# A change to a kernel

A Trainium2 kernel in raw Bass. Each change is traced through the code before it is run; then its result is given, and at the end why.

## The inputs

From the reference program:

~~~python
D_MODEL = 1024
BATCH = 1
SEQ = 512
DEPTH = 2
DEC_BATCH = 8
DEC_SEQ = 8
PAST_LEN = 4096
PAGE_SIZE = 128
CONV_WIDTH = 512
CONV_K = 3
RET_HEADS = 4
RET_DK = 128
RET_DV = 256
RET_QK_WIDTH = RET_HEADS * RET_DK
RET_V_WIDTH = RET_HEADS * RET_DV
RET_CHUNK = 128
MEM_LEN = 256
MEM_HEADS = 4
MEM_HEAD_DIM = 128
MEM_WIDTH = MEM_HEADS * MEM_HEAD_DIM
N_BRANCH = 3
D_FF = 4 * D_MODEL
ROPE_BASE = 10000.0
LN_EPS = 1e-5
GN_EPS = 1e-6
DEEPNORM_ALPHA = (2 * DEPTH) ** 0.25
DEEPNORM_BETA = (8 * DEPTH) ** -0.25
SPLITS = (CONV_WIDTH, CONV_WIDTH, CONV_WIDTH, RET_QK_WIDTH, RET_QK_WIDTH,
          RET_V_WIDTH, RET_V_WIDTH, MEM_WIDTH, N_BRANCH * D_MODEL)
IN_WIDTH = sum(SPLITS)
kernel_name = "hybrid_conv_retention_memory_deepnorm_step"
_drawn_inputs = setup_inputs
def setup_inputs(seed: int = 0) -> dict:
    key = jax.random.key(seed)
    ks = jax.random.split(key, 24)
    f32 = jnp.float32
    nrm = lambda k, shape, scale: jax.random.normal(k, shape, f32) * scale
    return {
        "x_prompt": nrm(ks[0], (BATCH, SEQ, D_MODEL), 1.0),
        "x_sample": nrm(ks[1], (DEC_BATCH, DEC_SEQ, D_MODEL), 1.0),
        "cache_mem_k": nrm(ks[2], (DEPTH, DEC_BATCH, MEM_LEN, MEM_HEADS, MEM_HEAD_DIM), 1.0),
        "cache_mem_v": nrm(ks[3], (DEPTH, DEC_BATCH, MEM_LEN, MEM_HEADS, MEM_HEAD_DIM), 1.0),
        "state_conv": nrm(ks[4], (DEPTH, DEC_BATCH, CONV_K - 1, CONV_WIDTH), 1.0),
        "state_ret": nrm(ks[5], (DEPTH, DEC_BATCH, RET_HEADS, RET_DK, RET_DV), RET_DK ** -0.5),
        "mem_prompt": nrm(ks[6], (BATCH, MEM_LEN, D_MODEL), 1.0),
        "w_in": nrm(ks[7], (DEPTH, D_MODEL, IN_WIDTH), D_MODEL ** -0.5),
        "b_gate": nrm(ks[8], (DEPTH, N_BRANCH * D_MODEL), 0.02),
        "conv_w": nrm(ks[9], (DEPTH, CONV_K, CONV_WIDTH), CONV_K ** -0.5),
        "ret_gn_g": 1.0 + nrm(ks[10], (DEPTH, RET_V_WIDTH), 0.02),
        "w_conv_out": nrm(ks[11], (DEPTH, CONV_WIDTH, D_MODEL), CONV_WIDTH ** -0.5),
        "w_ret_out": nrm(ks[12], (DEPTH, RET_V_WIDTH, D_MODEL), RET_V_WIDTH ** -0.5),
        "w_mem_out": nrm(ks[13], (DEPTH, MEM_WIDTH, D_MODEL), MEM_WIDTH ** -0.5),
        "w_out": nrm(ks[14], (DEPTH, D_MODEL, D_MODEL), DEEPNORM_BETA * D_MODEL ** -0.5),
        "w_mem_kv": nrm(ks[15], (DEPTH, D_MODEL, 2 * MEM_WIDTH), D_MODEL ** -0.5),
        "ln1_g": 1.0 + nrm(ks[16], (DEPTH, D_MODEL), 0.02),
        "ln1_b": nrm(ks[17], (DEPTH, D_MODEL), 0.02),
        "w_up": nrm(ks[18], (DEPTH, D_MODEL, D_FF), D_MODEL ** -0.5),
        "w_down": nrm(ks[19], (DEPTH, D_FF, D_MODEL), DEEPNORM_BETA * D_FF ** -0.5),
        "ln2_g": 1.0 + nrm(ks[20], (DEPTH, D_MODEL), 0.02),
        "ln2_b": nrm(ks[21], (DEPTH, D_MODEL), 0.02),
    }
def setup_inputs(seed=0):
    import zlib
    import numpy as np
    out = dict(_drawn_inputs(seed))
    spreads = {}
    factors = {'b_gate': 8.0, 'ret_gn_g': 8.0}
    for name, (base, spread) in spreads.items():
        noise = np.random.default_rng([zlib.crc32(name.encode()), seed]).standard_normal(out[name].shape)
        drawn = base * np.exp(spread * noise) if base else spread * noise
        out[name] = __import__('jax').numpy.asarray(drawn.astype(out[name].dtype))
    for name, factor in factors.items():
        out[name] = (out[name] * factor).astype(out[name].dtype)
    return out
~~~

## The kernel

This version passes the check below. Parts that the changes do not touch are left out, as marked.

~~~python
import numpy as np
import concourse.bass as bass
from concourse import mybir
F32 = mybir.dt.float32
F32R = mybir.dt.float32r
ALU = mybir.AluOpType
ACT = mybir.ActivationFunctionType
AX = mybir.AxisListType
DEPTH = 2
D = 1024
SEQ, NB, TS = 512, 8, 8
NS = NB * TS
N = NS + SEQ
HALF = N // 2
P = 128
KT = D // P
# ... lines 17 to 19 left out
ALPHA = (2 * DEPTH) ** 0.25
LN_EPS, GN_EPS = 1e-5, 1e-6
ATT_SCALE = P ** -0.5
RET_SCALE = DK ** -0.5
LOG_G = [float(np.log1p(-np.exp2(-5.0 - h))) for h in range(H)]
G_CHUNK = [float(np.exp(CHUNK * g)) for g in LOG_G]
G_TS = [float(np.exp(TS * g)) for g in LOG_G]
PAD = NB * (TS + 2) + SEQ + 2
C_CB, C_CC, C_CH, C_RQ, C_MQ, C_GATE = 0, 512, 1024, 1536, 4608, 5120
T_RQK, T_RV, T_RG, T_RO, T_KV, T_MQ, T_CC, T_CH, T_CB = 0, 8, 16, 24, 40, 48, 52, 56, 60
T_AM, T_WO, T_FF, TILES = 64, 96, 104, 168
STATE_RING = 6
GRP = NB // 2
# ... lines 33 to 38 stand in the diff
K_SIN = K_COS + N
K_DMP = K_SIN + N
K_DMS = K_DMP + H * P
K_QDP = K_DMS + H * NS
K_QDS = K_QDP + H * P
K_KDP = K_QDS + H * NS
K_KDS = K_KDP + H
K_ID = K_KDS + H * GRP
K_MEAN = K_ID + P
K_ALL = K_MEAN + P
# ... lines 49 to 72 left out
def layers(nc, xT, memT, kT_cache, v_cache, conv_state, ret_state, w_in, w_conv_out, w_ret_out,
           w_mem_out, w_out, w_mem_kv, w_up, w_down, vectors, table,
# ... lines 75 to 83 left out
    stage = place("stage", [P, 2, KT, 2 * P], F32)
    w_hi = place("w_hi", [P, RING, PIECE], F32R)
    w_lo = place("w_lo", [P, RING, PIECE], F32R)
# ... lines 87 to 93 left out
    rot4 = place("rot4", [P, 4, 2, HALF], F32, a_bhi)
# ... lines 95 to 102 left out
    S = place("S", [P, H, DV], F32, a_r + 8192)
# ... lines 104 to 140 left out
    relu4 = c_at("relu4", [P, 4, HALF], F32, 0)
    y = c_at("y", [P, KT, N], F32, 2 * N)
    shift = c_at("shift", [P, N], F32, 9728)
    racc, dacc, sqacc, var = (place(n, [P, N], F32, a_g + 4 * N * i)
                              for i, n in enumerate(("racc", "dacc", "sqacc", "var")))
    sq = place("sq", [P, 2, N], F32, a_g + 20 * N)
    table_sb = place("table_sb", [P, K_ALL], F32)
# ... lines 148 to 163 left out
    ident = table_sb[:, K_ID:K_ID + P]
    per_d = table_sb[:, K_MEAN:K_MEAN + P]
    def const3(first, a, b, p=P):
        return table_sb[0:p, first:first + a * b].rearrange("p (a b) -> p a b", a=a)
# ... lines 168 to 177 left out
    qb = nc.alloc_psum_tensor("qb", [P, 4, 512], F32)
    def pair(par):
        return gp[:, 2 * par:2 * par + 2, 0:HALF]
    COLS = (slice(0, HALF), slice(HALF, N))
    def halves(ap):
        return ap.rearrange("p (a b) -> p a b", a=2)
    sem = nc.alloc_semaphore
    split_done = sem("split_done")
    tile_done = sem("tile_done")
    pair_free = [sem(f"pair_free{i}") for i in range(2)]
    stage_full = [sem(f"stage_full{i}") for i in range(2)]
    hi_done = sem("hi_done")
    split_begun = sem("split_begun")
    side_full = [sem(f"side_full{i}") for i in range(4)]
# ... lines 192 to 198 stand in the diff
    oT_ready = sem("oT_ready")
    kv_full = [sem(f"kv_full{i}") for i in range(KV_RING)]
    kv_used = sem("kv_used")
    x_ready = [sem(f"x_ready{h}") for h in range(2)]
    half_done = sem("half_done")
    rot_a, rot_a_done = sem("rot_a"), sem("rot_a_done")
    relu_a, hidden_a = sem("relu_a"), sem("hidden_a")
    added_a = sem("added_a")
# ... lines 207 to 243 left out
    block_cm = nc.Block()
    block = block_cm.__enter__()
    @block.sync
    def _(sp):
        def load(l, t, half, src):
            sp.wait_ge(split_done, l * TILES + t + 2)
            rows = src.shape[0] * src.shape[1] // P
            sp.dma_start(stage[:, half, 0:rows, :], src.rearrange("l (k p) c -> p (l k) c", p=P)).then_inc(stage_full[half], 16)
# ... lines 252 to 280 stand in the diff
                sp.wait_ge(y_ready[h], k + 1)
                sp.dma_start(yT[k * P:(k + 1) * P, COLS[h]], y[:, k, COLS[h]]).then_inc(y_out, 16)
        sp.wait_ge(y_out, 32 * KT)
        sp.wait_ge(km_out, 32 * DEPTH)
        sp.wait_ge(st_out, 16 * DEPTH)
        sp.wait_ge(tail_out, 16 * DEPTH)
        for i in range(STATE_RING):
            sp.wait_ge(s_out_done[i], 16 * state_loads(i) * DEPTH)
    @block.gpsimd
    def _(pool):
        pool.sem_inc(split_done, RING)
        def split_four(l, first, rows=(KT, KT)):
            n = l * TILES + first
            for s in range(RING):
                pool.wait_ge(tile_done, n + s + 1)
                if s % 2 == 0:
                    pool.wait_ge(stage_full[s // 2], l * (TILES * 4) + first * 4 + 16)
                pool.sem_inc(split_begun, 1)
                nk = rows[s // 2]
                raw = stage[:, s // 2, 0:nk, (s % 2) * P:(s % 2 + 1) * P]
                hi, lo = (w[:, s, 0:nk * P].rearrange("p (k c) -> p k c", k=nk) for w in (w_hi, w_lo))
                nc.gpsimd.tensor_scalar(hi, raw, 1.0, 1.0, ALU.mult, ALU.mult).then_inc(hi_done, 1)
                pool.wait_ge(hi_done, n + s + 1)
                for k in range(0, nk, 2):
                    ins = nc.gpsimd.tensor_tensor(lo[:, k:k + 2, :], raw[:, k:k + 2, :],
                                                  hi[:, k:k + 2, :].bitcast(F32), ALU.subtract)
                ins.then_inc(split_done, 1)
        def layer(l, last):
            with pool.Fori(0, T_AM // RING - 1) as it:
                split_four(l, it * RING + RING)
            with pool.Fori(0, (T_WO - T_AM) // RING) as it:
# ... lines 312 to 321 stand in the diff
        pe.sem_inc(tile_done, RING)
        def product(l, t, half_t, i, hi, lo, nk=KT, wait_k=None, within=None):
            pe.wait_ge(split_done, l * TILES + t + 1 + RING)
            pe.wait_ge(pair_free[i % 2], l * (TILES // 2) + half_t + 1)
            n, last = 0, None
            for k in range(nk):
                if wait_k is not None:
                    wait_k(k)
                for w, x in ((w_hi, hi), (w_hi, lo), (w_lo, hi)):
                    for half in range(2):
                        last = mm(gp[:, 2 * (i % 2) + half, 0:HALF], w[:, i % 4, k * P:(k + 1) * P],
# ... lines 333 to 337 left out
        def half_product(l, t, part):
            i = t % 2
            if part == 0:
                pe.wait_ge(split_done, l * TILES + t + 1 + RING)
                pe.wait_ge(pair_free[i], l * (TILES // 2) + t // 2 + 1)
            for k in range(part * KT // 2, (part + 1) * KT // 2):
                for n, (w, x) in enumerate(((w_hi, x_hi), (w_hi, x_lo), (w_lo, x_hi))):
                    for half in range(2):
                        last = mm(gp[:, 2 * i + half, 0:HALF], w[:, t % 4, k * P:(k + 1) * P],
                                  x[:, k, half * HALF:(half + 1) * HALF], start=(k == n == 0),
                                  stop=(k == KT - 1 and n == 2))
            if part == 1:
                last.then_inc(tile_done, 1)
        def half_rows(j, half, hi, lo, ks):
            for k in ks:
                for n, (w, x) in enumerate(((w_hi, hi), (w_hi, lo), (w_lo, hi))):
                    last = mm(gp[:, j, 0:HALF], w[:, j, k * P:(k + 1) * P], x(k, half), start=(k == n == 0),
                              stop=(k == KT - 1 and n == 2))
            return last
        def may_start_a(l, t, j):
# ... lines 358 to 363 stand in the diff
                pe.wait_ge(x_ready[0], x_count(l, t) + k + 1)
                for j in range(2):
                    last = half_rows(j, 0, *X, [k])
                    if k == KT - 1:
                        last.then_inc(half_done, 1)
                if k == KT // 2 - 1:
                    ks_between()
            for j in (2, 3):
                may_start_a(l, t, j)
                half_rows(j, 0, *X, range(KT)).then_inc(half_done, 1)
        def four_b(l, t, bank_free):
            for j in range(2):
                pe.wait_ge(bank_free, l * 4 + j + 1)
            for k in range(KT):
                pe.wait_ge(x_ready[1], x_count(l, t) + k + 1)
                for j in range(2):
                    last = half_rows(j, 1, *X, [k])
                    if k == KT - 1:
                        last.then_inc(tile_done, 1)
            for j in (2, 3):
                pe.wait_ge(bank_free, l * 4 + j + 1)
                half_rows(j, 1, *X, range(KT)).then_inc(tile_done, 1)
        def x_count(l, t):
            return l * 16 + (8 if t >= T_FF else 0)
        def closing_four(l, t, x, hi, lo):
            for j in range(4):
                may_start_a(l, t, j)
                half_rows(j, 0, hi, lo, range(KT)).then_inc(half_done, 1)
            for j in range(4):
                pe.wait_ge(added_a, l * 8 + 4 * x + j + 1)
                last = half_rows(j, 1, hi, lo, range(KT // 2))
                if j == 0:
                    norm_stats(l, x, 0)
                last = half_rows(j, 1, hi, lo, range(KT // 2, KT))
                last.then_inc(tile_done, 1)
        def tiles_of(buf, first=None):
            def get(k, half):
                if first is None:
                    return buf[:, k, half * HALF:(half + 1) * HALF]
                return buf[:, bass.ds(first + k, 1), half * HALF:(half + 1) * HALF].rearrange("p a b -> p (a b)")
            return get
        X = (tiles_of(x_hi), tiles_of(x_lo))
# ... lines 406 to 411 left out
        def average(bank, rows, start=True, stop=True):
            last = f32(qb[:, bank, 0:HALF], per_d, rows, start=start, stop=stop)
            if stop:
                last.then_inc(side_full[bank], 1)
        def norm_shift(l, x):
            pe.wait_ge(shift_sum, l * 2 + x + 1)
            for h in range(2):
                take(l, h, ("shift", x))
                average(h, racc[:, COLS[h]])
        def norm_stats(l, x, h):
            n, cols = l * 2 + x, COLS[h]
# ... lines 423 to 430 left out
            else:
                pe.wait_ge(pair_free[1], l * (TILES // 2) + (T_FF, TILES)[x] // 2 + 1)
# ... lines 433 to 439 left out
        for l in range(DEPTH):
            four_a(l, T_RQK, ks_between=lambda: norm_stats(l - 1, 1, 1) if l else None)
            four_b(l, T_RQK, rot_a)
            for i in range(4, 8):
                product(l, T_RQK + i, (T_RQK + i) // 2, i, *X)
            with pe.Fori(0, 2) as j:
                for i in (0, 2):
                    pe.wait_ge(split_done, l * TILES + j * 4 + T_RV + i + 2 + RING)
                    for t in (1, 2, 3, 4, 0):
                        first = 0 if t == 0 else NS + (t - 1) * P
                        if t == 1:
                            pe.wait_ge(pair_free[0], l * (TILES // 2) + j * 2 + (T_RV + i) // 2 + 1)
                        elif t == 0:
                            pe.wait_ge(pair_free[1], l * (TILES // 2) + j * 2 + (T_RV + i) // 2 + 1)
# ... lines 454 to 530 left out
            def sample_states(step, hp):
# ... lines 532 to 536 left out
                for h in (2 * hp, 2 * hp + 1):
                    for g in range(2):
                        rows = slice(g * GT, (g + 1) * GT)
# ... lines 540 to 549 left out
            pe.wait_ge(table_in, 16)
# ... lines 551 to 610 left out
            for i in range(4):
                t = T_KV + i
                pe.wait_ge(split_done, l * TILES + t + 1 + RING)
                pe.wait_ge(pair_free[i % 2], l * (TILES // 2) + t // 2 + 1)
# ... lines 615 to 621 left out
            for i in (0, 2):
                t = T_KV + 4 + i
                pe.wait_ge(split_done, l * TILES + t + 2 + RING)
                for m in range(2):
                    pe.wait_ge(pair_free[m], l * (TILES // 2) + t // 2 + 1)
# ... lines 627 to 756 left out
            def mlp(g, first=False, last=False):
# ... lines 758 to 760 left out
                for i in range(4 * first, 8):
                    product(l, g * 16 + T_FF + i, g * 8 + (T_FF + i) // 2, i, *X)
# ... lines 763 to 765 left out
                            within=(lambda: norm_shift(l, 1)) if last and i == SHIFT_TILES else None)
                if last:
                    closing_four(l, TILES - 4, 1, *B)
            mlp(0, first=True)
            with pe.Fori(1, 3) as g:
                mlp(g)
            mlp(3, last=True)
            if l == DEPTH - 1:
                norm_stats(l, 1, 1)
# ... lines 775 to 784 stand in the diff
            tile_is_done(act, l, t)
            ins = act_fn(halves(gate[:, i, :]), pair(i % 2), ACT.Sigmoid, bias=vcol(V_BG + br * KT + tile))
            free_pair(ins, i)
        for l in range(DEPTH):
            def turn(l, j, src, dst):
                act_fn(dst[:, 0], src(slice(0, P)), ACT.Copy)
                act_fn(dst[0:64, 1], src(slice(64, P)), ACT.Copy)
                return act_fn(dst[64:P, 1], src(slice(0, 64)), ACT.Copy)
            def rot_first_half(l, j):
                act.wait_ge(half_done, l * 16 + j + 1)
                act.wait_ge(rot_done, l * 8 + 2)
                turn(l, j, lambda p: gp[p, j, 0:HALF], rot4[:, j]).then_inc(rot_a, 1)
# ... lines 797 to 799 left out
            act.wait_ge(x_ready[1], l * 16 + 8)
# ... lines 801 to 803 left out
            for j in range(4):
                tile_is_done(act, l, T_RQK + j)
                act.wait_ge(rot_a_done, l * 4 + j + 1)
                turn(l, j, lambda p: gp[p, j, 0:HALF], rot4[:, j]).then_inc(rot_in, 1)
                act.wait_ge(rot_in, l * 8 + j + 1)
                act.sem_inc(pair_free[j // 2], 1)
            for i in range(4, 8):
                tile_is_done(act, l, T_RQK + i)
                act.wait_ge(rot_done, l * 8 + i + 1)
                turn(l, i, lambda p: gp[p, 2 * (i % 2):2 * (i % 2) + 2, 0:HALF],
                     rot[:, i % 2].rearrange("p c (a b) -> p c a b", a=2)).then_inc(rot_in, 1)
                act.wait_ge(rot_in, l * 8 + i + 1)
                act.sem_inc(pair_free[i % 2], 1)
# ... lines 817 to 822 left out
            for i in range(4):
                cols = slice(i * 2 * P, (i + 1) * 2 * P)
                act.wait_ge(values_done, l * 4 + i + 1)
                act_fn(v[:, 1:5, cols], gp[:, 0:2, :].rearrange("p a (b c) -> p (a b) c", b=2), ACT.Copy).then_inc(v_ready, 1)
                act.wait_ge(v_ready, l * 8 + 2 * i + 1)
                act.sem_inc(pair_free[0], 1)
                tile_is_done(act, l, T_RV + 2 * i + 1)
                act_fn(v[:, 0, cols], gp[:, 2, 0:2 * P], ACT.Copy).then_inc(v_ready, 1)
                act.wait_ge(v_ready, l * 8 + 2 * i + 2)
                act.sem_inc(pair_free[1], 1)
            def sigmoid(i):
                tile_is_done(act, l, T_RG + i)
                if i >= 2:
                    act.wait_ge(pair_free[i % 2], l * (TILES // 2) + (T_RG + i - 2) // 2 + 2)
                act_fn(halves(tmp[:, i % 2, :]), pair(i % 2), ACT.Sigmoid).then_inc(sig_in, 1)
            def root(c, n):
                act.wait_ge(var_in, l * 5 + c + 1)
                act_fn(sd[:, 0:n], ve[:, 0:n], ACT.Sqrt).then_inc(std_in, 1)
            act.wait_ge(vec_in, l * 16 + 16)
            act.wait_ge(rot_done, l * 8 + 8 + 2)
            def turned(c):
                for bank in (2, 3):
                    filled(act, l, bank, ("ot", c))
                    act_fn(oT[:, 4 * (bank - 2):4 * (bank - 1), NS + c * P:NS + (c + 1) * P],
                           qb[:, bank, :].rearrange("p (a b) -> p a b", a=4), ACT.Copy).then_inc(oT_ready, 1)
                    act.wait_ge(oT_ready, l * 8 + 2 * c + bank - 1)
                    act.sem_inc(side_free[bank], 1)
# ... lines 850 to 895 left out
            for i in range(4):
                if i == 0:
                    act.wait_ge(pair_free[1], l * (TILES // 2) + (T_RO + 7) // 2 + 2)
                gate_tile(l, T_RO + 8 + i, i, 1, 4 + i)
            for i in range(4):
                tile_is_done(act, l, T_KV + i)
                act_fn(km[:, i, :], gp[:, 2 * (i % 2), 0:ML], ACT.Copy).then_inc(km_ready, 1)
                act.wait_ge(km_ready, l * 8 + i + 1)
                act.sem_inc(pair_free[i % 2], 1)
            for i in (0, 2):
                tile_is_done(act, l, T_KV + 5 + i)
                for m in range(2):
                    act_fn(vm[:, m, i * P:(i + 2) * P], gp[:, 2 * m, 0:2 * P], ACT.Copy).then_inc(km_ready, 1)
                    act.wait_ge(km_ready, l * 8 + 4 + i + m + 1)
                    act.sem_inc(pair_free[m], 1)
            act.dma_start(kT_new[bass.ds(l, 1), :, :, :].rearrange("l p h m -> (l p) h m"), km[:, :, :]).then_inc(km_out, 16)
            act.dma_start(v_new[bass.ds(l, 1), :, :].rearrange("l (m p) c -> p (l m) c", p=P), vm[:, :, :]).then_inc(km_out, 16)
            for t0, buf, s in ((T_MQ, mq, mq_ready), (T_CC, cc, cc_in)):
                for i in range(4):
                    tile_is_done(act, l, t0 + i)
                    act_fn(halves(buf[:, i, :]), pair(i % 2), ACT.Copy).then_inc(s, 1)
                    act.wait_ge(s, l * 4 + i + 1)
                    act.sem_inc(pair_free[i % 2], 1)
# ... lines 919 to 921 left out
            def cache_in(i):
                src = (kT_cache[bass.ds(l, 1), i, :, :].rearrange("l p c -> (l p) c") if i < NB else
                       v_cache[bass.ds(l, 1), i - NB, :, :].rearrange("l (m p) c -> p (l m) c", p=P))
                dst = kv_slot(i) if i < NB else kv_slot(i).rearrange("p (m c) -> p m c", m=2)
                act.dma_start(dst, src).then_inc(kv_full[i % KV_RING], 16)
# ... lines 927 to 935 left out
            def conv_gate(n):
                t = T_AM + 4 * (n // 2) + n % 2
                if n >= 4:
                    act.wait_ge(pair_free[n % 2], l * (TILES // 2) + (t - 8 + 2) // 2 + 2)
# ... lines 940 to 950 left out
            def transposed(h):
                b0 = 2 * (h % 2)
                for m in range(2):
# ... lines 954 to 956 left out
                    act_fn(pT[:, m, :], qb[:, b0 + m, :], ACT.Copy).then_inc(side_free[b0 + m], 1)
# ... lines 958 to 977 left out
            for g in range(2):
                ins = act_fn(pr_s[:, g, :], qb[:, 3, g * ML:(g + 1) * ML], ACT.Exp, bias=nb[:, 0, g:g + 1],
                             scale=ATT_SCALE, accum_out=rs[:, 0, g:g + 1])
# ... lines 981 to 986 left out
            act_fn(ov[:, :], qb[:, 1, 0:2 * P], ACT.Copy).then_inc(side_free[1], 1)
# ... lines 988 to 991 left out
            for m in range(KT):
                if m == 0:
                    act.wait_ge(m_ready, l * 8 + 8)
                act_fn(r[:, m, :], x_hi[:, m, :].bitcast(F32), ACT.Copy, scale=ALPHA).then_inc(scaled_in, 1)
            def norm(x, start_next):
                n = l * 2 + x
                last = l == DEPTH - 1 and x == 1
# ... lines 999 to 1001 left out
                act_fn(halves(shift[:, :]), qb[:, 0:2, 0:HALF], ACT.Copy, scale=KT / SHIFT_TILES).then_inc(shift_in, 1)
                act.wait_ge(shift_in, n + 1)
                for bank in (0, 1):
                    act.sem_inc(side_free[bank], 1)
                for k in range(4):
# ... lines 1007 to 1009 left out
                    act_fn(sq[:, k % 2, :], r[:, k, :], ACT.Square).then_inc(sq_ready, 1)
                def square(h, k):
                    if h == 0:
                        act.wait_ge(added_a, n * 4 + k - 4 + 1)
                    else:
                        act.wait_ge(pair_free[(k - 4) // 2],
# ... lines 1016 to 1020 left out
                    act_fn(sq[:, k % 2, COLS[h]], r[:, k, COLS[h]], ACT.Square).then_inc(half_sq[h], 1)
                def mean_square(h):
                    filled(act, l, h, ("mean", x))
                    act_fn(shift[:, COLS[h]], qb[:, h, 0:HALF], ACT.Square).then_inc(mean_sq_in, 1)
                def root_of(h):
                    act.wait_ge(lvar_in, n * 2 + h + 1)
                    act_fn(var[:, COLS[h]], var[:, COLS[h]], ACT.Sqrt).then_inc(lstd_in, 1)
                def high(h, k):
                    act.wait_ge(y1_ready[h], n * 8 + k + 1)
                    if last:
                        act_fn(y[:, k, COLS[h]], r[:, k, COLS[h]], ACT.Identity, bias=vcol(b + k)).then_inc(y_ready[h], 1)
                    else:
                        act_fn(x_hi[:, k, COLS[h]], r[:, k, COLS[h]], ACT.Identity, bias=vcol(b + k)).then_inc(xh_in[h], 1)
                for k in range(4, 7):
                    square(0, k)
                act_fn(warm[:, :], per_d[:, 0:1], ACT.Sqrt)
                square(0, 7)
                mean_square(0)
                root_of(0)
                square(1, 4)
                high(0, 0)
                square(1, 5)
                high(0, 1)
                square(1, 6)
# ... lines 1045 to 1054 stand in the diff
                    high(1, k)
                start_next(2)
                for k in range(3, 5):
                    high(1, k)
                start_next(3)
                for k in range(5, KT):
                    high(1, k)
            def relu_first_half(j):
                act.wait_ge(half_done, l * 16 + 8 + j + 1)
                act.wait_ge(hid_ready, l * 32 + 2)
                act_fn(relu4[:, j, :], gp[:, j, 0:HALF], ACT.Relu).then_inc(relu_a, 1)
            act_fn(lb1_scaled[:, :], vec[:, V_LB1:V_LB1 + KT], ACT.Copy, scale=ALPHA).then_inc(lb1_in, 1)
            norm(0, relu_first_half)
            def residual(k):
                if k == 0:
                    act.wait_ge(lb1_in, l + 1)
                for h in range(2):
                    act.wait_ge(x_ready[h], l * 16 + 8 + k + 1)
                act_fn(r[:, k, :], r[:, k, :], ACT.Identity, bias=lb1_scaled[:, k:k + 1], scale=ALPHA).then_inc(r_ready, 1)
            def relu_tile(g, i):
                tile_is_done(act, l, g * 16 + T_FF + i)
                act.wait_ge(hid_ready, l * 32 + g * 8 + i + 1)
                act_fn(halves(relu[:, i % 2, :]), pair(i % 2), ACT.Relu).then_inc(relu_in, 1)
                act.wait_ge(relu_in, l * 32 + g * 8 + i + 1)
                act.sem_inc(pair_free[i % 2], 1)
            for j in range(4):
                tile_is_done(act, l, T_FF + j)
                act.wait_ge(hidden_a, l * 4 + j + 1)
                act_fn(relu4[:, j, :], gp[:, j, 0:HALF], ACT.Relu).then_inc(relu_in, 1)
                act.wait_ge(relu_in, l * 32 + j + 1)
                act.sem_inc(pair_free[j // 2], 1)
# ... lines 1086 to 1089 left out
            with act.Fori(1, 4) as g:
                for i in range(8):
                    relu_tile(g, i)
            norm(1, (lambda j: rot_first_half(l + 1, j)) if l < DEPTH - 1 else (lambda j: None))
    @block.vector
    def _(dve):
# ... lines 1096 to 1100 left out
            dve.wait_ge(dve_step, steps[0])
        def split(hi, lo, x):
            link(vec_.tensor_copy(hi, x))
            return vec_.tensor_tensor(lo, x, hi.bitcast(F32), ALU.subtract)
        for i in range(2):
            dve.sem_inc(pair_free[i], 1)
        for i in range(4):
            dve.sem_inc(side_free[i], 1)
        dve.sem_inc(rot_done, 2)
# ... lines 1110 to 1118 stand in the diff
            dve.sem_clear(dve_step)
            steps[0] = 0
            def rotate(dst, pair_of, cols):
                link(vec_.tensor_tensor(pair_of[:, 0], pair_of[:, 0], table_sb[:, K_COS + cols.start:K_COS + cols.stop],
                                        ALU.mult))
                link(vec_.tensor_tensor(pair_of[:, 1], pair_of[:, 1], table_sb[:, K_SIN + cols.start:K_SIN + cols.stop],
                                        ALU.mult))
                return vec_.tensor_tensor(dst[:, cols], pair_of[:, 0], pair_of[:, 1], ALU.add)
            for j in range(4):
                dve.wait_ge(rot_a, l * 4 + j + 1)
                rotate(qT[:, j], rot4[:, j], COLS[0]).then_inc(rot_a_done, 1)
            for j in range(4):
                dve.wait_ge(rot_in, l * 8 + j + 1)
                rotate(qT[:, j], rot4[:, j], COLS[1]).then_inc(rot_done, 1)
            for i in range(4, 8):
                dve.wait_ge(rot_in, l * 8 + i + 1)
                rotate(kT[:, i - 4], rot[:, i % 2], slice(0, N)).then_inc(rot_done, 1)
            def swish(i):
                dve.wait_ge(sig_in, l * 8 + i + 1)
                vec_.scalar_tensor_tensor(halves(sil[:, i, :]), pair(i % 2), vcol(V_GN + i), halves(tmp[:, i % 2, :]),
                                          ALU.mult, ALU.mult).then_inc(pair_free[i % 2], 1)
# ... lines 1140 to 1150 left out
            def group_norm(c, groups):
# ... lines 1152 to 1154 left out
                for h in range(groups):
                    ins = vec_.tensor_scalar(on[:, h, :], qb[:, 2 + h // 2, (h % 2) * DV:(h % 2 + 1) * DV],
                                             mv[:, h, 0:1], rstd[:, h:h + 1], ALU.subtract, ALU.mult)
                    if h % 2:
                        ins.then_inc(side_free[2 + h // 2], 1)
            def decays(c):
                cols = slice(NS + c * P, NS + (c + 1) * P)
                link(vec_.tensor_tensor(qd[:, :, :], qT[:, :, cols], const3(K_QDP, H, P), ALU.mult))
                filled(dve, l, 0, ("sc", c))
                vec_.tensor_tensor(sc[:, :, :], qb[:, 0, :].rearrange("p (a b) -> p a b", a=H),
                                   const3(K_DMP, H, P), ALU.mult).then_inc(side_free[0], 1)
# ... lines 1166 to 1176 left out
            def gated(k):
# ... lines 1178 to 1182 left out
                vec_.tensor_tensor(b_lo[:, k, NS:N], t, b_hi[:, k, NS:N].bitcast(F32), ALU.subtract).then_inc(b_ready, 1)
            def masked_queries():
                link(vec_.memset(q_of[:, :, :, :], 0.0))
                for b in range(NB):
                    cols, own = slice(b * TS, (b + 1) * TS), slice(b % GRP * TS, (b % GRP + 1) * TS)
# ... lines 1188 to 1201 left out
                vec_.tensor_tensor(dst[0:NS, :].rearrange("p (a b) -> p a b", a=H), keys.rearrange("p (a b) -> p a b", a=H),
                                   const3(K_KDS + step * H, H, 1, NS).to_broadcast([NS, H, P]), ALU.mult).then_inc(knb_ready, 1)
            def new_state(step, hp):
                for g in range(2):
                    filled(dve, l, g, ("kvs", 2 * step + hp))
                    for h in (2 * hp, 2 * hp + 1):
                        s = s_in(2 * step + g)[:, h, :]
                        ins = vec_.scalar_tensor_tensor(s, s, G_TS[h], qb[:, g, (h % 2) * DV:(h % 2 + 1) * DV],
                                                        ALU.mult, ALU.add)
# ... lines 1211 to 1216 stand in the diff
            group_norm(0, H)
            decays(1)
            swish(0)
            swish(1)
            spread(1, H)
            state(1)
            group_norm(1, H)
            decays(2)
# ... lines 1225 to 1263 left out
            for g in range(2):
                cols = slice(g * GT, (g + 1) * GT)
# ... lines 1266 to 1275 left out
            for j in range(2):
                for i in range(4):
                    tile_is_done(dve, l, T_RO + 8 * j + 4 + i)
                    vec_.tensor_tensor(halves(r[:, 4 * j + i, :]), pair(i % 2), halves(gate[:, i, :]),
                                       ALU.mult).then_inc(pair_free[i % 2], 1)
            dve.wait_ge(hist_in, l * 16 + 16)
            for i in range(4):
# ... lines 1283 to 1293 left out
                link(vec_.tensor_tensor(upr[:, 2:2 + HALF - NS], gp[:, b0, NS:HALF], c3[:, NS:HALF], ALU.mult))
                vec_.tensor_tensor(upr[:, 2 + HALF - NS:2 + SEQ], gp[:, b0 + 1, 0:HALF], c3[:, HALF:N],
                                   ALU.mult).then_inc(pair_free[i % 2], 1)
                dve.wait_ge(pair_free[i % 2], l * (TILES // 2) + (T_CH + i) // 2 + 2)
                link(vec_.tensor_copy(tail[:, i, 0:2 * NB].rearrange("p (b t) -> p b t", b=NB), us[:, :, TS:TS + 2]))
                link(vec_.tensor_copy(tail[:, i, 2 * NB:2 * NB + 2], upr[:, SEQ:SEQ + 2]))
                for w in range(3):
                    wc = vcol(V_CONV + 4 * w + i)
                    for dst, src in ((c3[:, 0:NS].rearrange("p (b t) -> p b t", b=NB), us[:, :, w:w + TS]),
                                     (c3[:, NS:N], upr[:, w:w + SEQ])):
                        if w == 0:
                            ins = vec_.tensor_scalar(dst, src, wc, None, ALU.mult)
                        else:
                            ins = vec_.scalar_tensor_tensor(dst, src, wc, dst, ALU.mult, ALU.add)
                    link(ins)
            for i in range(4):
                tile_is_done(dve, l, T_CB + i)
                vec_.tensor_tensor(halves(cc[:, i, :]), pair(i % 2), halves(cc[:, i, :]), ALU.mult).then_inc(pair_free[i % 2], 1)
                dve.wait_ge(pair_free[i % 2], l * (TILES // 2) + (T_CB + i) // 2 + 2)
                split(b_hi[:, i, :], b_lo[:, i, :], cc[:, i, :]).then_inc(z_ready, 1)
            def maxima(n, view, rows):
                link(vec_.reduce_max(mx[:, n % 2, 0:rows], view, axis=AX.X))
                vec_.tensor_scalar(nb[:, n % 2, 0:rows], mx[:, n % 2, 0:rows], -ATT_SCALE, None, ALU.mult).then_inc(nb_ready, 1)
# ... lines 1317 to 1331 left out
            def head_out(h):
# ... lines 1333 to 1335 left out
                vec_.tensor_tensor(b_lo[:, 4 + h, NS:N], qb[:, b0, :], b_hi[:, 4 + h, NS:N].bitcast(F32),
                                   ALU.subtract).then_inc(side_free[b0], 1)
            def branch_out(br, n):
                t, m, i = T_AM + 16 * br + 4 * (n // 2) + 2 + n % 2, n, n % 4
                tile_is_done(dve, l, t)
                vec_.tensor_tensor(halves(tmp[:, i % 2, :]), pair(i % 2), halves(gate[:, i, :]),
                                   ALU.mult).then_inc(pair_free[i % 2], 1)
                dve.wait_ge(pair_free[i % 2], l * (TILES // 2) + t // 2 + 2)
# ... lines 1344 to 1387 left out
            vec_.tensor_tensor(o_lo, o4, o_hi.bitcast(F32), ALU.subtract).then_inc(side_free[0], 1)
            for n in range(KT):
                branch_out(1, n)
            def norm(x, ahead):
# ... lines 1392 to 1395 left out
                def add(m):
                    tile_is_done(dve, l, t0 + m)
                    vec_.tensor_tensor(halves(r[:, m, :]), halves(r[:, m, :]), pair(m % 2),
                                       ALU.add).then_inc(pair_free[m % 2], 1)
                    dve.wait_ge(pair_free[m % 2], l * (TILES // 2) + (t0 + m) // 2 + 2)
# ... lines 1401 to 1409 left out
                def add_half(h, k):
                    j = k - 4
                    half = vec_.tensor_tensor
                    if h == 0:
                        dve.wait_ge(half_done, l * 16 + 4 + 8 * x + j + 1)
                        half(r[:, k, COLS[0]], r[:, k, COLS[0]], gp[:, j, 0:HALF], ALU.add).then_inc(added_a, 1)
                        dve.wait_ge(added_a, n * 4 + j + 1)
                    else:
                        tile_is_done(dve, l, t0 + k)
                        half(r[:, k, COLS[1]], r[:, k, COLS[1]], gp[:, j, 0:HALF], ALU.add).then_inc(pair_free[j // 2], 1)
                        dve.wait_ge(pair_free[j // 2], l * (TILES // 2) + (t0 + 4) // 2 + 1 + j % 2 + 1)
# ... lines 1421 to 1426 left out
                def half_square(h, k):
                    dve.wait_ge(half_sq[h], n * 4 + k - 4 + 1)
                    vec_.tensor_tensor(sqacc[:, COLS[h]], sqacc[:, COLS[h]], sq[:, k % 2, COLS[h]],
                                       ALU.add).then_inc(half_sq_added[h], 1)
                    dve.wait_ge(half_sq_added[h], n * 3 + k - 4 + 1)
                def variance(h):
                    dve.wait_ge(mean_sq_in, n * 2 + h + 1)
                    filled(dve, l, 2 + h, ("sq", x))
                    vec_.scalar_tensor_tensor(var[:, COLS[h]], qb[:, 2 + h, 0:HALF], LN_EPS, shift[:, COLS[h]],
                                              ALU.add, ALU.subtract).then_inc(lvar_in, 1)
                def inverse(h):
                    dve.wait_ge(lstd_in, n * 2 + h + 1)
                    link(vec_.reciprocal(qb[:, 2 + h, 0:HALF], var[:, COLS[h]]))
                def centre(h, k):
                    link(vec_.tensor_tensor(r[:, k, COLS[h]], r[:, k, COLS[h]], qb[:, h, 0:HALF], ALU.subtract))
                def scale(h, k):
                    vec_.scalar_tensor_tensor(r[:, k, COLS[h]], r[:, k, COLS[h]], vcol(g + k), qb[:, 2 + h, 0:HALF],
                                              ALU.mult, ALU.mult).then_inc(y1_ready[h], 1)
                def low(h, k):
                    if not last:
                        dve.wait_ge(xh_in[h], n * 8 + k + 1)
                        vec_.scalar_tensor_tensor(x_lo[:, k, COLS[h]], r[:, k, COLS[h]], vcol(b + k),
                                                  x_hi[:, k, COLS[h]].bitcast(F32), ALU.add,
                                                  ALU.subtract).then_inc(x_ready[h], 1)
                def normal(h, k):
                    if k + 1 < KT:
                        centre(h, k + 1)
                    scale(h, k)
                    if k:
                        low(h, k - 1)
                def finished(h):
                    low(h, KT - 1)
                    dve.wait_ge(y1_ready[h], n * 8 + 8)
                    for bank in (h, 2 + h):
                        dve.sem_inc(side_free[bank], 1)
# ... lines 1462 to 1467 left out
                vec_.tensor_tensor(racc[:, :], r[:, 0, :], r[:, 1, :], ALU.add).then_inc(shift_sum, 1)
# ... lines 1469 to 1474 left out
                link(vec_.scalar_tensor_tensor(dacc[:, :], shift[:, :], -float(SHIFT_TILES), racc[:, :], ALU.mult, ALU.add))
# ... lines 1476 to 1478 left out
                dve.sem_inc(d_ready, 1)
# ... lines 1480 to 1484 left out
                dve.sem_inc(d_ready, 1)
# ... lines 1486 to 1500 left out
                variance(0)
                add_half(1, 4)
                half_sums(1, 4)
                inverse(0)
                centre(0, 0)
                normal(0, 0)
                add_half(1, 5)
                half_square(1, 4)
                half_sums(1, 5)
                normal(0, 1)
                add_half(1, 6)
                half_square(1, 5)
                half_sums(1, 6)
                normal(0, 2)
# ... lines 1515 to 1520 stand in the diff
                variance(1)
                inverse(1)
                centre(1, 0)
                for k in range(KT):
                    normal(1, k)
                finished(1)
            def merged_ahead(m):
                dve.wait_ge(scaled_in, l * 8 + m + 1)
# ... lines 1529 to 1531 left out
            def group(g, first_step, first=False, last=False):
# ... lines 1533 to 1537 left out
                def hidden(i, t, cols):
                    glink(vec_.tensor_tensor(t, t, t, ALU.mult))
                    glink(vec_.tensor_copy(b_hi[:, i, cols], t))
                    return vec_.tensor_tensor(b_lo[:, i, cols], t, b_hi[:, i, cols].bitcast(F32), ALU.subtract)
                if first:
                    for j in range(4):
                        dve.wait_ge(relu_a, l * 4 + j + 1)
                        hidden(j, relu4[:, j, :], COLS[0]).then_inc(hidden_a, 1)
                    for j in range(4):
                        dve.wait_ge(relu_in, l * 32 + j + 1)
                        hidden(j, relu4[:, j, :], COLS[1]).then_inc(hid_ready, 1)
                for i in range(4 * first, 8):
                    dve.wait_ge(relu_in, l * 32 + g * 8 + i + 1)
                    hidden(i, relu[:, i % 2, :], slice(0, N)).then_inc(hid_ready, 1)
                if first:
                    dve.wait_ge(r_ready, l * 8 + 8)
                if not last:
                    for m in range(KT):
                        tile_is_done(dve, l, g * 16 + T_FF + 8 + m)
                        vec_.tensor_tensor(halves(r[:, m, :]), halves(r[:, m, :]), pair(m % 2),
                                           ALU.add).then_inc(pair_free[m % 2], 1)
                return n[0]
            base = steps[0] + group(0, steps[0], first=True)
            with dve.Fori(1, 3) as g:
# ... lines 1562 to 1566 left out
            if l < DEPTH - 1:
                for h in range(2):
                    dve.wait_ge(x_ready[h], l * 16 + 24)
# ... lines 1570 to 1574 left out
def shape_table():
    t = np.zeros((P, K_ALL), np.float32)
# ... lines 1577 to 1584 left out
    t[:, K_DMP:K_DMP + H * P] = keep.reshape(P, -1)
# ... lines 1586 to 1597 left out
def kernel(**inputs):
# ... lines 1599 to 1602 left out
    def columns(x):
        return x.reshape(DEPTH, -1, P).transpose(0, 2, 1)
    ins = {
        "xT": c(np.concatenate([a["x_sample"].reshape(NS, D), a["x_prompt"].reshape(SEQ, D)]).T),
        "memT": c(a["mem_prompt"].reshape(ML, D).T),
        "kT_cache": c(a["cache_mem_k"].transpose(0, 1, 4, 3, 2).reshape(DEPTH, NB, P, H * ML)),
        "v_cache": c(a["cache_mem_v"].reshape(DEPTH, NB, ML, CW)),
        "conv_state": c(a["state_conv"].reshape(DEPTH, NB, 2, 4, P).transpose(0, 4, 3, 1, 2).reshape(DEPTH, P, 64)),
# ... lines 1611 to 1613 left out
        ins[w] = c(a[w])
# ... lines 1615 to 1633 left out
~~~

## The check

Each version is built for the chip and then run in the instruction-level simulator with its race detector on. The run must end, and the outputs must be finite and agree with the reference within bounds. A version can fail by a data race, a semaphore race, a deadlock, NaN or inf, wrong values, a read of memory that it has not written, or a refusal by the build. The simulator fills memory that was never written with NaN and refuses most reads of bytes that still belong to an earlier tile.

## Change 1, to the kernel above

~~~diff
--- before.py
+++ after.py
@@ -33,6 +33,7 @@
 GT = GRP * TS
 KV_RING = 5
 SHIFT_TILES = 2
+LAST_BY_POOL = 3
 RING = 4
 PIECE = KT * P
 K_COS = 0
@@ -192,7 +193,11 @@
     side_free = [sem(f"side_free{i}") for i in range(4)]
     dve_step = sem("dve_step")
     table_in, vec_in, hist_in, mem_in = (sem(n) for n in ("table_in", "vec_in", "hist_in", "mem_in"))
-    x_in = [[sem(f"x_in{h}_{k}") for k in range(KT)] for h in range(2)]
+    x_in = [[sem(f"x_in{h}_{p}") for p in range(KT // 2)] for h in range(2)]
+    rope_in = sem("rope_in")
+    first_in = [sem(f"first_in{q}") for q in range(KT)]
+    first_hi, first_split = sem("first_hi"), sem("first_split")
+    last_mean_in, last_centred = sem("last_mean_in"), sem("last_centred")
     s_in_full = [sem(f"s_in_full{i}") for i in range(STATE_RING)]
     s_out_done = [sem(f"s_out_done{i}") for i in range(STATE_RING)]
     values_done = sem("values_done")
@@ -252,29 +257,42 @@
         def four(l, t, w, col, rows=slice(0, D)):
             for i in range(2):
                 load(l, t + 2 * i, i, w[bass.ds(l, 1), rows, bass.ds(col + i * 2 * P, 2 * P)])
-        with sp.Fori(0, DEPTH) as l:
-            with sp.Fori(0, 6) as j:
+        def x_pair(h, p):
+            rows = slice(2 * p * P, (2 * p + 2) * P)
+            return dict(out=r[:, 2 * p:2 * p + 2, COLS[h]], in_=xT[rows, COLS[h]].rearrange("(k p) c -> p k c", p=P))
+        for q in range(KT):
+            rows = slice(q % 4 * 2 * P, (q % 4 + 1) * 2 * P)
+            src = w_in[0:1, rows, C_RQ + q // 4 * 2 * P:C_RQ + (q // 4 + 1) * 2 * P]
+            sp.dma_start(stage[:, q // 4, q % 4 * 2:q % 4 * 2 + 2, :],
+                         src.rearrange("l (k p) c -> p (l k) c", p=P)).then_inc(first_in[q], 16)
+        for p in range(KT // 2):
+            sp.dma_start(**x_pair(1, p)).then_inc(x_in[1][p], 16)
+        sp.dma_start(table_sb[:, 0:K_DMP], table[:, 0:K_DMP]).then_inc(rope_in, 16)
+        four(0, 4 + T_RQK, w_in, 512 + C_RQ)
+        sp.dma_start(table_sb[:, K_DMP:K_ALL], table[:, K_DMP:K_ALL]).then_inc(table_in, 16)
+        for l in range(DEPTH):
+            for j in range(2 if l == 0 else 0, 6):
                 four(l, j * 4 + T_RQK, w_in, j * 512 + C_RQ)
-            with sp.Fori(0, 2) as j:
+            for j in range(2):
                 four(l, j * 8 + T_RO, w_in, j * 512 + C_GATE + D)
                 four(l, j * 8 + T_RO + 4, w_ret_out, j * 512)
-            with sp.Fori(0, 2) as j:
+            for j in range(2):
                 four(l, j * 4 + T_KV, w_mem_kv, j * 512)
             four(l, T_MQ, w_in, C_MQ)
             four(l, T_CC, w_in, C_CC)
-            with sp.Fori(0, 2) as j:
+            for j in range(2):
                 four(l, j * 4 + T_CH, w_in, j * (C_CB - C_CH) + C_CH)
             for br, w in ((0, w_conv_out), (1, w_mem_out)):
-                with sp.Fori(0, 4) as j:
+                for j in range(4):
                     load(l, j * 4 + T_AM + 16 * br, 0,
                          w_in[bass.ds(l, 1), :, bass.ds(j * 2 * P + C_GATE + 2 * D * br, 2 * P)])
                     load(l, j * 4 + T_AM + 16 * br + 2, 1, w[bass.ds(l, 1), :, bass.ds(j * 2 * P, 2 * P)])
-            with sp.Fori(0, 2) as j:
+            for j in range(2):
                 four(l, j * 4 + T_WO, w_out, j * 512)
-            with sp.Fori(0, 4) as g:
-                with sp.Fori(0, 2) as j:
+            for g in range(4):
+                for j in range(2):
                     four(l, g * 16 + j * 4 + T_FF, w_up, g * D + j * 512)
-                with sp.Fori(0, 2) as j:
+                for j in range(2):
                     four(l, g * 16 + j * 4 + T_FF + 8, w_down, j * 512, bass.ds(g * D, D))
         for h in range(2):
             for k in range(KT):
@@ -312,10 +330,25 @@
                 split_four(l, it * RING + T_AM, rows=(KT, KT // 2))
             with pool.Fori(0, (TILES - T_WO) // RING + 1 - last) as it:
                 split_four(l, it * RING + T_WO)
-        split_four(0, 0)
+        for q in range(KT):
+            pool.wait_ge(first_hi, q + 1)
+            for k in (q % 4 * 2, q % 4 * 2 + 1):
+                hi, lo = (w[:, q // 4 * 2:q // 4 * 2 + 2, k * P:(k + 1) * P] for w in (w_hi, w_lo))
+                ins = nc.gpsimd.tensor_tensor(lo, stage[:, q // 4, k, :].rearrange("p (s c) -> p s c", s=2),
+                                              hi.bitcast(F32), ALU.subtract)
+            ins.then_inc(first_split, 1)
+            if q % 4 == 3:
+                pool.wait_ge(first_split, q + 1)
+                pool.sem_inc(stage_full[q // 4], 16)
+                pool.sem_inc(hi_done, 2)
+                pool.sem_inc(split_done, 2)
         with pool.Fori(0, DEPTH - 1) as l:
             layer(l, False)
         layer(DEPTH - 1, True)
+        pool.wait_ge(last_mean_in, 1)
+        for k in range(LAST_BY_POOL, KT):
+            nc.gpsimd.tensor_tensor(r[:, k, COLS[1]], r[:, k, COLS[1]], racc[:, COLS[1]],
+                                    ALU.subtract).then_inc(last_centred, 1)
     @block.tensor
     def _(pe):
         mm = nc.tensor.matmul
@@ -358,6 +391,17 @@
             pe.wait_ge(split_done, l * TILES + t + j + 1 + RING)
             pe.wait_ge(pair_free[j // 2], l * (TILES // 2) + t // 2 + 1)
         def four_a(l, t, ks_between):
+            if l == 0 and t == T_RQK:
+                for two in range(2):
+                    pe.wait_ge(pair_free[two], 1)
+                    for k in range(KT):
+                        pe.wait_ge(first_split, 4 * two + k // 2 + 1)
+                        pe.wait_ge(x_ready[0], k + 1)
+                        for j in (2 * two, 2 * two + 1):
+                            last = half_rows(j, 0, *X, [k])
+                            if k == KT - 1:
+                                last.then_inc(half_done, 1)
+                return
             for j in range(2):
                 may_start_a(l, t, j)
             for k in range(KT):
@@ -775,10 +819,16 @@
     @block.scalar
     def _(act):
         act_fn = nc.scalar.activation
-        for h in range(2):
-            for k in range(KT):
-                act.dma_start(r[:, k, COLS[h]], xT[k * P:(k + 1) * P, COLS[h]]).then_inc(x_in[h][k], 16)
-        act.dma_start(table_sb[:, :], table).then_inc(table_in, 16)
+        for p in range(KT // 2):
+            rows = slice(2 * p * P, (2 * p + 2) * P)
+            act.dma_start(r[:, 2 * p:2 * p + 2, COLS[0]],
+                          xT[rows, COLS[0]].rearrange("(k p) c -> p k c", p=P)).then_inc(x_in[0][p], 16)
+        for q in range(KT):
+            act.wait_ge(first_in[q], 16)
+            hi = w_hi[:, q // 4 * 2:q // 4 * 2 + 2, q % 4 * 2 * P:(q % 4 + 1) * 2 * P]
+            act_fn(hi.rearrange("p s (k c) -> p k s c", k=2),
+                   stage[:, q // 4, q % 4 * 2:q % 4 * 2 + 2, :].rearrange("p k (s c) -> p k s c", s=2),
+                   ACT.Copy).then_inc(first_hi, 1)
         def free_pair(ins, i):
             ins.then_inc(pair_free[i % 2], 1)
         def gate_tile(l, t, i, br, tile):
@@ -1045,10 +1095,15 @@
                 high(0, 2)
                 high(0, 3)
                 square(1, 7)
-                for k in range(4, KT):
+                for k in range(4, 6 if last else KT):
                     high(0, k)
                 mean_square(1)
+                if last:
+                    act_fn(racc[:, COLS[1]], qb[:, 1, 0:HALF], ACT.Copy).then_inc(last_mean_in, 1)
                 root_of(1)
+                if last:
+                    high(0, 6)
+                    high(0, 7)
                 start_next(0)
                 start_next(1)
                 for k in range(3):
@@ -1110,9 +1165,10 @@
         dve.sem_inc(hid_ready, 2)
         for h in range(2):
             for k in range(KT):
-                dve.wait_ge(x_in[h][k], 16)
+                if k % 2 == 0:
+                    dve.wait_ge(x_in[h][k // 2], 16)
                 split(x_hi[:, k, COLS[h]], x_lo[:, k, COLS[h]], r[:, k, COLS[h]]).then_inc(x_ready[h], 1)
-        dve.wait_ge(table_in, 16)
+        dve.wait_ge(rope_in, 16)
         for h in range(2):
             dve.wait_ge(x_ready[h], 8)
         for l in range(DEPTH):
@@ -1211,6 +1267,7 @@
                     ins.then_inc(side_free[g], 1)
             link(vec_.memset(S[:, :, :], 0.0))
             dve.wait_ge(rot_done, l * 8 + 8 + 2)
+            dve.wait_ge(table_in, 16)
             decays(0)
             spread(0, H)
             state(0)
@@ -1515,6 +1572,21 @@
                 half_square(1, 6)
                 normal(0, 3)
                 add_half(1, 7)
+                if last:
+                    normal(0, 4)
+                    normal(0, 5)
+                    variance(1)
+                    normal(0, 6)
+                    normal(0, 7)
+                    dve.wait_ge(last_mean_in, 1)
+                    for k in range(LAST_BY_POOL):
+                        centre(1, k)
+                    inverse(1)
+                    for k in range(KT):
+                        if k >= LAST_BY_POOL:
+                            dve.wait_ge(last_centred, k - LAST_BY_POOL + 1)
+                        scale(1, k)
+                    return
                 for k in range(4, KT):
                     normal(0, k)
                 finished(0)
~~~

### Trace

1. Diff in order.
   - Constant `LAST_BY_POOL = 3`.
   - Semaphores: `x_in` becomes 2×4; `rope_in`, eight `first_in`, `first_hi`, `first_split`, `last_mean_in` and `last_centred` are new.
   - SP: eight quarter loads into `stage`, x half 1 in pairs, the table in two parts, `four(0, 4 + T_RQK)`, and Fori turned into Python loops.
   - Pool: `split_four(0, 0)` is replaced by a loop over q; five subtractions on `r[:, 3:8, COLS[1]]` come at the end.
   - PE: a first-layer branch in `four_a`.
   - ACT: x half 0 in pairs, eight copies into `w_hi`; in the last norm, a copy of `qb` bank 1 to `racc`, and `high(0, 6)`, `high(0, 7)` moved.
   - DVE: x waits per pair, `rope_in` early, `table_in` before `decays(0)`, and a new last-norm tail that returns early.

2. Quarter loads. For q=0, rows 0:256 and columns C_RQ..+256 go to `stage[:, 0, 0:2, :]`. For q=3, rows 768:1024 go to k 6:8. For q=7, half 1, k 6:8, columns C_RQ+256..+512. Source and destination are both [128, 2, 256]. That is the layout `four(0, 0, w_in, C_RQ)` gave. Each has its own semaphore, so no partial counts mix.

3. ACT copies. For q=5, `hi` is `w_hi[:, 2:4, 512:768]`, viewed [P, 2, 2, 128] as p k s c; the source is `stage[:, 1, 2:4, :]` viewed the same way. Slot 2+s, block k receives columns s*128 of row block k, as `split_four` did. An ACT write to F32R from F32 also occurs in `high`. The access is three free dims, with SBUF on both sides. `act.wait_ge(first_in[q], 16)` covers the bytes read.

4. Pool loop. At q=5, k is 2 and 3; `lo` is `w_lo[:, 2:4, k*P:(k+1)*P]`, [P, 2, 128], and `stage[:, 1, k, :]` splits to the same shape. `first_hi >= 6` covers both hi blocks. Each Pool core reads only its own partitions, and ACT's writes are covered by the wait. The increment sits on the second subtraction; the Trainium skill's GPSIMD page has each core take its share of instruction N+1 after N, and completion needs all eight, so the first one has finished too.

5. Could the hand-made counts disagree? After q=3: `stage_full[0]`=16, `hi_done`=2, `split_done`=4+2=6. SP's load for t=4 waits `split_done >= 6` and overwrites stage half 0, whose readers (ACT, Pool) finished before `first_split >= 4`. After q=7: `stage_full[1]`=16, `hi_done`=4, `split_done`=8; t=6 waits 8. `split_four(0, 4)` needs `stage_full` >= 0+16+16 = 32: 16 by hand plus the DMA's 16. The DMA is issued only after the hand increment, since `split_done` follows it on the Pool queue, so no wait can be met by a mixture. `hi_done >= 5` needs the new tensor_scalar. Counts agree.

6. The Trainium skill's DMA page says a DMA semaphore is to be dedicated and 0 at its first DMA use; `stage_full` stands at 16 then. The reason that page works out for trouble is several sources filling one count while in flight. Here the full 16 of the DMA is still required above an ordered base. The printed count holds; whether some check objects is a residual risk.

7. `split_begun` loses four increments. Does a wait depend on them? The printed lines contain only the Pool increment. Deciding uses, if any, are left out, so this stays a risk and not a finding.

8. PE branch. For two=0, k=0: `first_split >= 1`; k=7: `>= 4`. For two=1: 5 to 8. Blocks k=2q', 2q'+1 are written by q'=k//2, so both hi and lo are present. Each `pair_free[two] >= 1` matches `may_start_a` at l=0, t=0. `half_done` rises for j=0,1,2,3 in order. `four_b` and slot reuse by Pool (`tile_done >= 5`) come after. The skipped `ks_between` is None-returning at l=0.

9. SP sequence. Can it stall? `four(0, 4)` waits for 6 and 8, which need only the quarter loads and ACT and Pool. `rope_in` is issued before it and `table_in` after; DVE's early wait is on `rope_in`. The l=0 loop resumes at j=2, so tiles 0-3 and 4-7 are each loaded once. The remaining loops keep their order and indices; Python integers in `bass.ds(l, 1)` already occur on ACT.

10. x pairs. `r[:, 2p:2p+2]` receives rows 2p*128 to (2p+2)*128 rearranged p k c. DVE waits at k=0,2,4,6 on `x_in[h][k // 2]`, before both k's splits.

11. Table. `K_DMP = K_SIN + N`, so `rope_in` covers exactly what `rotate` reads. `const3` values used by `decays(0)` follow DVE's `table_in` wait. PE has its own `table_in` wait before the transposes. ACT's `per_d` read in `warm` follows `square(0, 6)`, ordered after DVE through `added_a`.

12. Last norm, is there a cycle? DVE: `add_half(1, 7)`, `normal(0, 4)`, `normal(0, 5)` (y1_ready[0] = n*8+6), then `variance(1)` waits for `mean_sq_in`. ACT: `square(1, 7)`, `high(0, 4)`, `high(0, 5)` (needs n*8+6, given), `mean_square(1)`, racc copy, `root_of(1)`. `variance(1)` feeds `root_of(1)`. DVE's `normal(0, 6)` and `normal(0, 7)` feed ACT's two later highs. `inverse(1)` gets `lstd_in`. No cycle.

13. `racc` reuse. Earlier writers are DVE; PE's readers feed bank 1, and ACT reaches the copy after `filled` on ("mean"). PE's exact operands are in left-out lines. The sq statistic has its own accumulator `sqacc`. Bank 1 is next read by DVE `centre(1, 0)`, after `last_mean_in`; meanwhile DVE uses banks 0, 2, 3. No two engines are on bank 1.

14. Pool on `r[:, 3..7, COLS[1]]`: F32 SBUF throughout, legal. ACT squares and DVE adds of those rows precede ACT's copy of bank 1's mean. DVE's concurrent `normal(0, ...)` touches COLS[0] and its `centre(1, k)` rows 0-2 of COLS[1], which is disjoint. `scale(1, 3)` waits `last_centred >= 1`, `scale(1, 7)` waits 5. Rows 0-2 are centred with `link`. ACT's `high(1, k)` follows `y1_ready[1]`, which reaches n*8+8.

15. The early return drops `finished` for both halves: `side_free` increments and a y1_ready wait. `low` does nothing when `last`, and no printed work on `qb` follows. PE's half-1 statistics use banks 1 and 3, which `finished(0)` never freed.

16. Weighing: no fault is established. The riskiest new access is Pool's in-place centring beside DVE, closed by `dve.wait_ge(last_centred, k - LAST_BY_POOL + 1)`. Left over are the unseen readers of `split_begun` (a hang if one exists) and the non-zero `stage_full`. A pass is forecast.

Verdict before the run: it passes the check (chance of passing: 75 in 100).

### Result

The version passed the check. It also gave the right result on a Trainium2 chip.

## Why change 1 passed

A near version failed with a data race:

~~~text
PsumBankConflict: PSUM bank conflict (core 0): DVE READ(qb) and the earlier Activation READ(qb) both use PSUM bank 5, partitions 0-31, and nothing orders them: the earlier instruction is Activation instruction #586 and engine DVE is only synchronized with Activation instructions through #585.
Prior Instruction I-16665 : ACT Activation out=[dt.float32@racc_102_set+288:[[576, 128], [1, 288]]] in=[dt.float32@qb_set+512:[[2048, 128], [1, 288]], 0, 1, 0] func=ActivationFunctionType.Copy  update:S[last_mean_in]++1
[cut]
~~~

From that version to this one:

~~~diff
--- before.py
+++ after.py
@@ -272,26 +272,26 @@
         sp.dma_start(table_sb[:, K_DMP:K_ALL], table[:, K_DMP:K_ALL]).then_inc(table_in, 16)
         for l in range(DEPTH):
-            with sp.Fori(2 if l == 0 else 0, 6) as j:
+            for j in range(2 if l == 0 else 0, 6):
                 four(l, j * 4 + T_RQK, w_in, j * 512 + C_RQ)
-            with sp.Fori(0, 2) as j:
+            for j in range(2):
                 four(l, j * 8 + T_RO, w_in, j * 512 + C_GATE + D)
                 four(l, j * 8 + T_RO + 4, w_ret_out, j * 512)
-            with sp.Fori(0, 2) as j:
+            for j in range(2):
                 four(l, j * 4 + T_KV, w_mem_kv, j * 512)
             four(l, T_MQ, w_in, C_MQ)
             four(l, T_CC, w_in, C_CC)
-            with sp.Fori(0, 2) as j:
+            for j in range(2):
                 four(l, j * 4 + T_CH, w_in, j * (C_CB - C_CH) + C_CH)
             for br, w in ((0, w_conv_out), (1, w_mem_out)):
-                with sp.Fori(0, 4) as j:
+                for j in range(4):
                     load(l, j * 4 + T_AM + 16 * br, 0,
                          w_in[bass.ds(l, 1), :, bass.ds(j * 2 * P + C_GATE + 2 * D * br, 2 * P)])
                     load(l, j * 4 + T_AM + 16 * br + 2, 1, w[bass.ds(l, 1), :, bass.ds(j * 2 * P, 2 * P)])
-            with sp.Fori(0, 2) as j:
+            for j in range(2):
                 four(l, j * 4 + T_WO, w_out, j * 512)
-            with sp.Fori(0, 4) as g:
-                with sp.Fori(0, 2) as j:
+            for g in range(4):
+                for j in range(2):
                     four(l, g * 16 + j * 4 + T_FF, w_up, g * D + j * 512)
-                with sp.Fori(0, 2) as j:
+                for j in range(2):
                     four(l, g * 16 + j * 4 + T_FF + 8, w_down, j * 512, bass.ds(g * D, D))
         for h in range(2):
@@ -1579,4 +1579,5 @@
                     normal(0, 6)
                     normal(0, 7)
+                    dve.wait_ge(last_mean_in, 1)
                     for k in range(LAST_BY_POOL):
                         centre(1, k)
~~~

The tight spot is `qb` bank 1 at the end of the last norm. ACT reads it twice: in `mean_square(1)`, and again in the new `act_fn(racc[:, COLS[1]], qb[:, 1, 0:HALF], ACT.Copy).then_inc(last_mean_in, 1)`. DVE reads the same bank in `centre(1, k)`.

Of ACT's signals `variance(1)` waits only for `mean_sq_in`, which the earlier Square raises, so it leaves the Copy unordered. `inverse(1)` would wait for `lstd_in`, raised after the Copy, but in the new tail it stands behind the three centres. The line that orders them is `dve.wait_ge(last_mean_in, 1)`, just before the loop over `range(LAST_BY_POOL)`.

The near version lacks that line. Its message names the Copy as Activation #586 with `update:S[last_mean_in]++1`, reading `qb_set+512`, and has DVE synchronized only through #585. That is likely the Square. The DVE READ is likely `centre(1, 0)`; the message does not give its instruction.

The deciding rule is in the message and in the Trainium skill's PSUM page: two engines may not be on one bank and quadrant at once, reads against reads included. Before the change there was no Copy, and `inverse(1)` with its wait preceded `centre(1, 0)`.

The other differing hunk only unrolls SP's loops and does not touch this pair.

The trace in hindsight. The forecast was right. Step 13 decided it: bank 1 "is next read by DVE `centre(1, 0)`, after `last_mean_in`". The near version failed at exactly that access without the wait. Step 16 ranks Pool's in-place centring as the riskiest access; the near run points to bank 1 instead.

Recounting gives the same numbers: `split_done` 6 and 8, `stage_full` 32, `hi_done` 5, `tile_done` 5, `last_centred` 1 and 5. One step is false in a detail: step 3 gives the slice for q=5 as `w_hi[:, 2:4, 512:768]`, but `q % 4 * 2 * P` is 256 there, so it is `w_hi[:, 2:4, 256:512]`, row blocks 2 and 3. Those are the blocks that its source `stage[:, 1, 2:4, :]` holds, so its conclusion stands.

The pass settles two doubts for this build: the four lost `split_begun` increments in step 7 starve no wait, and the non-zero `stage_full` of step 6 is accepted, with a right result on the chip too. Steps 7 and 13 rested partly on left-out lines, as did step 11's placing of PE's `table_in` wait "before the transposes".

To carry over. When a change adds a second engine's read of a PSUM bank and moves the other engine's read ahead of a wait that used to cover it, check that a wait that covers the added read stands before the other engine's first access, since two reads also conflict.
